# A change to a kernel

A Trainium2 kernel in Tile. Each change is traced through the code before it is run; then its result is given, and at the end why.

## The inputs

From the reference program:

~~~python
D_MODEL = 2048
BATCH = 1
SEQ = 512
DEPTH = 1
GRID_W = 64
CTX_LEN = 256
N_MIXERS = 3
N_MOD = 6
EPS = 1e-6
NEG_INF = -1e30
D_FF = 5632
FFN_CONV = 3
CHUNK = 128
A_WIDTH = 2 * D_MODEL
A_GROUPS = 16
NA_HEADS = 16
NA_HEAD_DIM = D_MODEL // NA_HEADS
NA_KH_MAX = 8
NA_KW = 16
RNN_WIDTH = D_MODEL
RNN_HEADS = 16
RNN_HEAD_DIM = RNN_WIDTH // RNN_HEADS
RNN_CONV = 4
RG_C = 8.0
N_A_LAYERS = (DEPTH + N_MIXERS - 1) // N_MIXERS
N_B_LAYERS = (DEPTH + N_MIXERS - 2) // N_MIXERS
N_C_LAYERS = (DEPTH + N_MIXERS - 3) // N_MIXERS
kernel_name = 'hybrid_interleaved_diffusion_block'
_drawn_inputs = setup_inputs
def setup_inputs(seed: int = 0) -> dict:
    key = jax.random.key(seed)
    ks = iter(jax.random.split(key, 32))
    def nrm(shape, scale):
        return jax.random.normal(next(ks), shape, jnp.float32) * scale
    D = D_MODEL
    nA, nB, nC = N_A_LAYERS, N_B_LAYERS, N_C_LAYERS
    a0 = jax.random.uniform(next(ks), (nC, 2, RNN_WIDTH), jnp.float32, 0.9, 0.999)
    s = a0 ** (1.0 / RG_C)
    c_lam = jnp.log(s) - jnp.log1p(-s)
    return {
        'x': nrm((BATCH, SEQ, D), 1.0),
        'c': nrm((BATCH, D), 1.0),
        'ctx': nrm((BATCH, CTX_LEN, D), 1.0),
        'c_ctx': nrm((D,), 1.0),
        'ada_w': nrm((DEPTH, D, N_MOD * D), D ** -0.5),
        'ada_b': nrm((DEPTH, N_MOD * D), 0.02),
        'norm_g': 1.0 + nrm((DEPTH, 2, D), 0.05),
        'ffn_w_up': nrm((DEPTH, D, 2 * D_FF), D ** -0.5),
        'ffn_conv_w': nrm((DEPTH, FFN_CONV, 2 * D_FF), FFN_CONV ** -0.5),
        'ffn_conv_b': nrm((DEPTH, 2 * D_FF), 0.02),
        'ffn_w_down': nrm((DEPTH, D_FF, D), D_FF ** -0.5),
        'a_w_in': nrm((nA, D, 2 * A_WIDTH), D ** -0.5),
        'a_g_v': 1.0 + nrm((nA, A_WIDTH), 0.05),
        'a_w_s': nrm((nA, A_GROUPS, CHUNK, CHUNK), CHUNK ** -0.5),
        'a_b_s': nrm((nA, A_GROUPS, CHUNK), 0.1),
        'a_w_out': nrm((nA, A_WIDTH, D), A_WIDTH ** -0.5),
        'b_w_qkv': nrm((nB, D, 3 * D), D ** -0.5),
        'b_rpb': nrm((nB, NA_HEADS, 2 * NA_KH_MAX - 1, 2 * NA_KW - 1), 0.2),
        'b_w_out': nrm((nB, D, D), D ** -0.5),
        'c_w_in': nrm((nC, D, 2 * RNN_WIDTH), D ** -0.5),
        'c_conv_w': nrm((nC, RNN_CONV, RNN_WIDTH), RNN_CONV ** -0.5),
        'c_conv_b': nrm((nC, RNN_WIDTH), 0.02),
        'c_w_gate': nrm((nC, 2, 2, RNN_HEADS, RNN_HEAD_DIM, RNN_HEAD_DIM), RNN_HEAD_DIM ** -0.5),
        'c_b_gate': nrm((nC, 2, 2, RNN_HEADS, RNN_HEAD_DIM), 0.1),
        'c_lam': c_lam,
        'c_w_out': nrm((nC, RNN_WIDTH, D), RNN_WIDTH ** -0.5),
        'final_g': 1.0 + nrm((D,), 0.05),
    }
def setup_inputs(seed=0):
    import zlib
    import numpy as np
    out = dict(_drawn_inputs(seed))
    spreads = {}
    factors = {'ffn_conv_b': 5.166}
    for name, (base, spread) in spreads.items():
        noise = np.random.default_rng([zlib.crc32(name.encode()), seed]).standard_normal(out[name].shape)
        drawn = base * np.exp(spread * noise) if base else spread * noise
        out[name] = jnp.asarray(drawn.astype(out[name].dtype))
    for name, factor in factors.items():
        out[name] = (out[name] * factor).astype(out[name].dtype)
    return out
~~~

## The kernel

This version passes the check below.

~~~python
from contextlib import ExitStack
import concourse.bass as bass
import concourse.tile as tile
from concourse import mybir
from concourse.masks import make_identity
F32 = mybir.dt.float32
F32R = mybir.dt.float32r
AF = mybir.ActivationFunctionType
ALU = mybir.AluOpType
P = 128
T = 512
D = 2048
ND = D // P
NT = T // P
AW = 4096
FF = 5632
NFC = FF // 512
EPS = 1e-6
LOOK = 2
HT = T // 2
PACE, HEAD, KEEP = 1.95, -1.0, 8
PIECES = ((1, 0, 1), (2, 0, 1), (3, 0, 1), (0, 0, 2), (1, 1, 2), (2, 1, 3), (3, 1, 3), (4, 1, 4),
          (5, 1, 5), (6, 1, 6), (7, 1, 8), (0, 2, 10), (1, 2, 12), (2, 3, 16), (3, 3, 16), (4, 4, 16),
          (5, 5, 16), (6, 6, 16), (7, 8, 16), (0, 10, 16), (1, 12, 16))
def build(tc, ctx, x, xT, cvec, adaT, ada_b, norm_g, w_in, g_v, w_sT, b_s, w_out,
          w_up, conv, w_down, final_g, outT):
    nc = tc.nc
    PSUM = bass.MemoryType.PSUM
    const = ctx.enter_context(tc.tile_pool(name="const", bufs=1))
    blk = ctx.enter_context(tc.tile_pool(name="blk", bufs=70))
    raw = ctx.enter_context(tc.tile_pool(name="raw", bufs=6))
    wpool = ctx.enter_context(tc.tile_pool(name="wpool", bufs=3))
    tmp = ctx.enter_context(tc.tile_pool(name="tmp", bufs=2))
    spat = ctx.enter_context(tc.tile_pool(name="spat", bufs=1))
    small = ctx.enter_context(tc.tile_pool(name="small", bufs=1))
    ps = ctx.enter_context(tc.tile_pool(name="ps", bufs=8, space=PSUM))
    def blk_t(dt=F32):
        return blk.tile([P, T], dt, tag="b", name="b")
    def tmp_t():
        return tmp.tile([P, T], F32, tag="t", name="t")
    def bank():
        return ps.tile([P, 512], F32, tag="p", name="p")
    def mm(out, lhsT, rhs, first, last):
        nc.tensor.matmul(out, lhsT, rhs, start=first, stop=last)
    def mm3(out, sh, sl, mh, ml, first, last):
        mm(out, sh, mh, first, False)
        mm(out, sh, ml, False, False)
        mm(out, sl, mh, False, last)
    def split(hi, lo, src):
        nc.scalar.activation(hi, src, AF.Copy)
        nc.vector.tensor_sub(lo, src, hi.bitcast(F32))
    ident = const.tile([P, P], F32, name="ident")
    make_identity(nc, ident)
    ones = const.tile([P, P], F32, name="ones")
    nc.vector.memset(ones, 1.0)
    eps = const.tile([P, 1], F32, name="eps")
    nc.vector.memset(eps, EPS)
    ident_r = const.tile([P, P], F32R, name="ident_r")
    nc.scalar.activation(ident_r, ident, AF.Copy)
    m = const.tile([P, 96], F32, name="m")
    m2 = const.tile([P, 2, 96], F32, name="m2")
    A = const.tile([P, 2, ND], F32, name="A")
    ssv = const.tile([P, NT, 8], F32, name="ssv")
    ssx = const.tile([P, NT, 4], F32, name="ssx")
    rv = const.tile([P, NT], F32, name="rv")
    state = {}
    def load_cb():
        c4 = blk_t()[0:4, :]
        nc.sync.dma_start(out=c4, in_=cvec.rearrange("o (j i) -> (o j) i", i=T))
        nc.scalar.activation(c4, c4, AF.Silu)
        ch, cl = blk_t(F32R)[0:4, :], blk_t(F32R)[0:4, :]
        split(ch, cl, c4)
        cb = spat.tile([P, D], F32, tag="s", name="cb")
        banks = [bank() for _ in range(4)]
        for a in range(4):
            sel = ident_r[0:4, a:a + 1].to_broadcast([4, P])
            mm(banks[a], sel, ch, True, False)
            mm(banks[a], sel, cl, False, True)
        state["cb"] = cb
        return [lambda a=a: nc.scalar.activation(cb[:, a * T:(a + 1) * T], banks[a], AF.Copy) for a in range(4)]
    def reload_cb():
        cb = spat.tile([P, D], F32, tag="s", name="cb")
        nc.sync.dma_start(out=cb, in_=cvec.to_broadcast([P, D]))
        nc.scalar.activation(cb, cb, AF.Silu)
        state["cb"] = cb
    def wload(src3, a, w):
        r = raw.tile([P, 1024], F32, tag="r", name="r")[:, :a * w]
        nc.sync.dma_start(out=r.rearrange("p (a w) -> p a w", a=a), in_=src3)
        return r
    def wsplit(src):
        w = src.shape[-1]
        h = wpool.tile([P, 1024], F32R, tag="h", name="wh")[:, :w]
        l = wpool.tile([P, 1024], F32R, tag="l", name="wl")[:, :w]
        split(h, l, src)
        return h, l
    def ada_load(j):
        return [wload(adaT[j * P:(j + 1) * P, b * 1024:(b + 1) * 1024].unsqueeze(1), 1, 1024) for b in range(2)]
    def ada_dot(j, b, r):
        nc.vector.scalar_tensor_tensor(r[b], r[b], 1.0, state["cb"][:, b * 1024:(b + 1) * 1024],
                                       op0=ALU.mult, op1=ALU.mult, accum_out=m2[:, b, j:j + 1])
    def finish_ada(js):
        nc.vector.tensor_add(m[:, js], m2[:, 0, js], m2[:, 1, js])
        nc.vector.tensor_add(m[:, js], m[:, js], bvec[:, js])
    def scale_col(i, d):
        j = (1 + 3 * i) * ND + d
        nc.vector.scalar_tensor_tensor(A[:, i, d:d + 1], m[:, j:j + 1], 1.0, ng[:, i, d:d + 1],
                                       op0=ALU.add, op1=ALU.mult)
    def rstd_cols(ss, n, w, out=None):
        def st():
            return small.tile([P, NT], F32, tag="st", name="st", bufs=6)[:, :w]
        s, v, r = st(), st(), st()
        out = r if out is None else out
        nc.scalar.activation(s, ss, AF.Sqrt, bias=eps[:, 0:1], scale=1.0 / n)
        nc.vector.tensor_scalar(v, ss, 1.0 / n, EPS, op0=ALU.mult, op1=ALU.add)
        nc.vector.reciprocal(r, s)
        nc.vector.scalar_tensor_tensor(s, r, -0.5, r, op0=ALU.mult, op1=ALU.mult)
        nc.vector.tensor_mul(s, s, v)
        nc.vector.scalar_tensor_tensor(out, s, 1.5, r, op0=ALU.add, op1=ALU.mult)
        return out
    def sum_cols(tiles, w):
        p = bank()
        for n in range(w):
            ts = slice(n * P, (n + 1) * P)
            for i, t in enumerate(tiles):
                mm(p[:, n:n + 1], t[:, ts], ones[:, 0:1], i == 0, i == len(tiles) - 1)
        return p[:, :w]
    def spread(r, w):
        p = bank()
        for n in range(w):
            mm(p[:, n * P:(n + 1) * P], r[:, n:n + 1].to_broadcast([P, P]), ident, True, True)
        return p[:, :w * P]
    def norm_out(i, src, d):
        t = tmp_t()
        j = 3 * i * ND + d
        nc.scalar.activation(t, src, AF.Identity, bias=m[:, j:j + 1], scale=A[:, i, d:d + 1])
        hi, lo = blk_t(F32R), blk_t(F32R)
        split(hi, lo, t)
        return hi, lo
    first = len(nc.cur_bb.bb.instructions)
    cb_copies = load_cb()
    bvec = const.tile([P, 96], F32, name="bvec")
    ng = const.tile([P, 2, ND], F32, name="ng")
    xt = {}
    def x_load(n):
        for q in range(4):
            xt[n, q] = blk_t()
            nc.sync.dma_start(out=xt[n, q], in_=x[n * P:(n + 1) * P, q * T:(q + 1) * T])
    x_load(0)
    ada_next = [ada_load(0), ada_load(ND)]
    nc.sync.dma_start(out=bvec, in_=ada_b)
    nc.sync.dma_start(out=ng, in_=norm_g)
    w0 = [wload(w_in[0:P, AW + c:AW + c + 1024].unsqueeze(1), 1, 1024) for c in (2048, 3072)]
    for n in range(1, NT):
        x_load(n)
    rx = [None] * NT
    nh, nl = [None] * ND, [None] * ND
    def x_squares(n, q):
        j = tmp_t()
        if n > 1 or q % 2:
            nc.vector.scalar_tensor_tensor(j, xt[n, q], 1.0, xt[n, q], op0=ALU.mult, op1=ALU.mult,
                                           accum_out=ssx[:, n, q:q + 1])
        else:
            nc.scalar.activation(j, xt[n, q], AF.Square, accum_out=ssx[:, n, q:q + 1])
    def scale_x(n, q):
        nc.vector.tensor_scalar(xt[n, q], xt[n, q], rx[n], None, op0=ALU.mult)
    def x_rstd(n):
        ssum = small.tile([P, 1], F32, tag="ss1", name="ss1")
        nc.vector.tensor_reduce(ssum, ssx[:, n, :], axis=mybir.AxisListType.X, op=ALU.add)
        r = small.tile([P, 1], F32, tag="rx", name="rx", bufs=NT)
        rx[n] = rstd_cols(ssum, D, 1, r)
        scale_x(n, 0)
    def turn(p, n, d):
        nc.tensor.transpose(p, xt[n, d // 4][:, (d % 4) * P:(d % 4 + 1) * P], ident)
    def mod_cols(d):
        finish_ada(slice(d, ND + d + 1, ND))
        scale_col(0, d)
    for q in range(4):
        x_squares(0, q)
        cb_copies[q]()
    x_rstd(0)
    nh[0], nl[0] = blk_t(F32R), blk_t(F32R)
    vb, turned = {}, {}
    def x_turn(n):
        turned[n] = bank()[:, :P]
        turn(turned[n], n, 0)
    def x_norm(n):
        ns = slice(n * P, (n + 1) * P)
        t = tmp_t()[:, :P]
        nc.scalar.activation(t, turned[n], AF.Identity, bias=m[:, 0:1], scale=A[:, 0, 0:1])
        split(nh[0][:, ns], nl[0][:, ns], t)
    x_turn(0)
    for j in (0, ND):
        for b in range(2):
            ada_dot(j, b, ada_next[j // ND])
    mod_cols(0)
    w0s = [[wpool.tile([P, 1024], F32R, tag=k, name="w" + k) for k in "hl"] for _ in range(2)]
    def w0_split(c):
        cs = slice((c % 2) * T, (c % 2 + 1) * T)
        split(w0s[c // 2][0][:, cs], w0s[c // 2][1][:, cs], w0[c // 2][:, cs])
    w0_split(0)
    x_norm(0)
    w0_split(1)
    for q in range(4):
        x_squares(1, q)
    w0_split(2)
    w0_split(3)
    fresh = []
    def x_evac():
        while fresh:
            n, cg, p = fresh.pop(0)
            vb[n, cg] = blk_t()
            nc.scalar.activation(vb[n, cg], p, AF.Copy)
    for n in range(NT):
        ns = slice(n * P, (n + 1) * P)
        more = n + 1 < NT
        if more:
            x_rstd(n + 1)
            if n + 2 < NT:
                for q in range(4):
                    x_squares(n + 2, q)
        done = []
        for c in range(4):
            if more and n and c == 2:
                x_turn(n + 1)
            h, l = w0s[c // 2]
            cs = slice((c % 2) * T, (c % 2 + 1) * T)
            p = bank()
            mm3(p, nh[0][:, ns], nl[0][:, ns], h[:, cs], l[:, cs], True, True)
            done.append((n, 4 + c, p))
        if more and not n:
            x_turn(1)
        fresh += done
        if n == 0:
            x_evac()
        if more:
            x_norm(n + 1)
            x_evac()
    def produce_steps(d):
        def load():
            ada_next[:] = [ada_load(d), ada_load(ND + d)]
        def dot(i, b):
            return lambda: ada_dot(i * ND + d, b, ada_next[i])
        def make():
            mod_cols(d)
            p = bank()
            for n in range(NT):
                turn(p[:, n * P:(n + 1) * P], n, d)
            nh[d], nl[d] = norm_out(0, p, d)
        def scales(d=d):
            for n in range(NT):
                scale_x(n, d // 4 + 1)
        steps = [dot(0, 0), dot(0, 1), dot(1, 0), dot(1, 1), make]
        if d % 4 == 2 and d < 12:
            steps.append(scales)
        return load, steps
    gv = const.tile([P, AW // P], F32, name="gv")
    cw = const.tile([P, 4, 2 * FF // P], F32, name="cw")
    fg = const.tile([P, ND], F32, name="fg")
    def late_consts():
        nc.sync.dma_start(out=gv, in_=g_v)
        nc.sync.dma_start(out=cw, in_=conv)
        nc.sync.dma_start(out=fg, in_=final_g)
    deferred = []
    def pop(k=1):
        for _ in range(k):
            if deferred:
                deferred.pop(0)()
    units = []
    def v_evac(n, cg, p, first, last):
        def f():
            if first:
                vb[n, cg] = blk_t()
                nc.scalar.activation(vb[n, cg], p, AF.Copy)
                return
            b = vb[n, cg]
            nc.vector.tensor_add(b, p, b)
            if last:
                nc.scalar.activation(b, b, AF.Gelu_apprx_tanh)
                j = tmp_t()
                nc.vector.scalar_tensor_tensor(j, b, 1.0, b, op0=ALU.mult, op1=ALU.mult,
                                               accum_out=ssv[:, n, cg:cg + 1])
        return f
    def v_prep(cg, k0, k1, kk, a):
        def f():
            return wsplit(wload(w_in[kk * P:(kk + a) * P, AW + cg * 512:AW + (cg + 1) * 512]
                                .rearrange("(a p) c -> p a c", p=P), a, 512))
        return f
    def v_comp(cg, k0, k1, kk, a):
        def f(w):
            h, l = w
            while any(nh[k] is None for k in range(kk, kk + a)):
                step()
            if kk == k0:
                state["vp"] = [bank() for _ in range(NT)]
            for n in range(NT):
                ts = slice(n * P, (n + 1) * P)
                for i in range(a):
                    k = kk + i
                    cs = slice(i * 512, (i + 1) * 512)
                    mm3(state["vp"][n], nh[k][:, ts], nl[k][:, ts], h[:, cs], l[:, cs],
                        k == k0, k == k1 - 1)
            if kk + a == k1:
                for n in range(NT):
                    deferred.append(v_evac(n, cg, state["vp"][n], k0 == 0, k1 == ND))
                pop(4)
        return f
    steps = []
    def step():
        steps.pop(0)()
    for d in range(1, ND):
        load, st = produce_steps(d)
        steps += [load] + st
    all_steps = len(steps)
    widths = []
    V0 = None
    for cg, k0, k1 in PIECES:
        if (cg, k0) == (3, 3):
            V0 = len(units)
        for kk in range(k0, k1, 2):
            a = min(2, k1 - kk)
            widths.append(a)
            units.append((v_prep(cg, k0, k1, kk, a), v_comp(cg, k0, k1, kk, a), None))
    V1 = len(units)
    def half_prep(src, k2):
        def f():
            return wsplit(wload(src(k2).rearrange("(a p) c -> p a c", p=P), 2, 512))
        return f
    yt = [None] * 32
    def rv_make():
        ss = small.tile([P, NT], F32, tag="ss", name="ss")
        nc.vector.tensor_reduce(ss, ssv, axis=mybir.AxisListType.X, op=ALU.add)
        rstd_cols(ss, AW, NT, rv)
    def sp_load(cg):
        wst = small.tile([P, 2, P], F32, tag="wst", name="wst")
        nc.sync.dma_start(out=wst, in_=w_sT[:, 2 * cg:2 * cg + 2, :])
        bst = small.tile([P, 2, P], F32, tag="bst", name="bst")
        nc.sync.dma_start(out=bst, in_=b_s[:, 2 * cg:2 * cg + 2, :].to_broadcast([P, 2, P]))
        state["wst"], state["bst"] = wst, bst
    def sp_prep(cg, c4):
        if cg == 0 and c4 == 0:
            state["sp"] = spat.tile([P, D], F32R, tag="s", name="sp")
        sp = state["sp"]
        s2, vh, vl = sp[:, :2 * P], sp[:, T:2 * T], sp[:, 2 * T:3 * T]
        if c4 % 2 == 0:
            split(s2[:, :P], s2[:, P:], state["wst"][:, c4 // 2, :])
        for n in range(NT):
            ns = slice(n * P, (n + 1) * P)
            v = vb[n, cg][:, c4 * P:(c4 + 1) * P]
            nc.scalar.activation(vh[:, ns], v, AF.Copy, scale=rv[:, n:n + 1])
            nc.vector.scalar_tensor_tensor(vl[:, ns], v, rv[:, n:n + 1], vh[:, ns].bitcast(F32),
                                           op0=ALU.mult, op1=ALU.subtract)
    def sp_comp(cg, c4):
        sp = state["sp"]
        s2, vh, vl = sp[:, :2 * P], sp[:, T:2 * T], sp[:, 2 * T:3 * T]
        gt = blk_t()
        gcol = gv[:, cg * 4 + c4:cg * 4 + c4 + 1]
        for b in range(2):
            p = bank()
            for n in (2 * b, 2 * b + 1):
                ns = slice(n * P, (n + 1) * P)
                o = p[:, (n % 2) * 2 * P:(n % 2 + 1) * 2 * P]
                mm(o, vh[:, ns], s2, True, False)
                mm(o, vl[:, ns], s2, False, True)
            p4 = p.rearrange("p (n a q) -> p n a q", n=2, a=2)
            g3 = gt[:, b * 2 * P:(b + 1) * 2 * P].rearrange("p (n q) -> p n q", n=2)
            nc.vector.scalar_tensor_tensor(
                g3, p4[:, :, 0, :], gcol, state["bst"][:, c4 // 2:c4 // 2 + 1, :].to_broadcast([P, 2, P]),
                op0=ALU.mult, op1=ALU.add)
            nc.vector.scalar_tensor_tensor(g3, p4[:, :, 1, :], gcol, g3, op0=ALU.mult, op1=ALU.add)
        state["gate", cg, c4] = gt
    def u_evac(cg, c4, p):
        def f():
            u = tmp_t()
            nc.scalar.activation(u, p, AF.Gelu_apprx_tanh)
            gt = state["gate", cg, c4]
            nc.vector.tensor_mul(gt, u, gt)
            yt[cg * 4 + c4] = gt
        return f
    def u_comp(cg, k2):
        def f(w):
            h, l = w
            if k2 == 0:
                if cg == 0:
                    pop(9)
                    rv_make()
                sp_load(cg)
                state["up"] = [bank() for _ in range(4)]
            if 3 <= k2 < 7:
                sp_comp(cg, k2 - 3)
            for c4 in range(4):
                for a in range(2):
                    k = 2 * k2 + a
                    cs = slice(a * 512 + c4 * P, a * 512 + (c4 + 1) * P)
                    mm3(state["up"][c4], h[:, cs], l[:, cs], nh[k], nl[k], k == 0, k == ND - 1)
            if k2 == ND // 2 - 1:
                for c4 in range(4):
                    deferred.append(u_evac(cg, c4, state["up"][c4]))
        return f
    for cg in range(8):
        src = lambda k2, cg=cg: w_in[k2 * 256:(k2 + 1) * 256, cg * 512:(cg + 1) * 512]
        for k2 in range(ND // 2):
            after = (lambda cg=cg, k2=k2: sp_prep(cg, k2 - 2)) if 2 <= k2 < 6 else None
            units.append((half_prep(src, k2), u_comp(cg, k2), after))
    O0 = len(units)
    ht = [None] * ND
    sacc = {}
    def sq_acc(key, d, ts=slice(0, T)):
        sq = (blk_t() if d == ND - 1 else tmp_t())[:, ts]
        nc.scalar.activation(sq, ht[d][:, ts], AF.Square)
        if key not in sacc:
            sacc[key] = blk_t()
            nc.vector.tensor_copy(sacc[key][:, ts], sq)
        elif d == ND - 1:
            sacc[key, ts.start] = sq
        else:
            nc.vector.tensor_add(sacc[key][:, ts], sacc[key][:, ts], sq)
    KH = 28
    def o_add(d, p, ts=slice(0, T)):
        nc.vector.scalar_tensor_tensor(ht[d][:, ts], p, m[:, 2 * ND + d:2 * ND + d + 1], ht[d][:, ts],
                                       op0=ALU.mult, op1=ALU.add)
    def y_split(k):
        yh, yl = blk_t(F32R), blk_t(F32R)
        split(yh, yl, yt[k])
        return yh, yl
    def o_wload(ps_, k):
        return wload(w_out[k * P:(k + 1) * P, ps_ * 1024:(ps_ + 1) * 1024].unsqueeze(1), 1, 1024)
    def o_prep(ps_, k):
        def f():
            w = o_wload(ps_, k)
            if k == 20:
                for d in range(ps_ * 8, ps_ * 8 + 8):
                    ht[d] = blk_t()
                    nc.sync.dma_start(out=ht[d], in_=xT[d * P:(d + 1) * P, :])
            return y_split(k) + wsplit(w)
        return f
    def o_comp(ps_, k):
        k1 = KH if ps_ else 32
        def f(w):
            yh, yl, h, l = w
            if k == 0:
                state["op"] = [bank() for _ in range(8)]
            for i in range(8):
                cs = slice(i * P, (i + 1) * P)
                mm3(state["op"][i], h[:, cs], l[:, cs], yh, yl, k == 0, k == k1 - 1)
            if k == k1 - 1:
                for i in range(8):
                    o_add(ps_ * 8 + i, state["op"][i])
                    if ps_ == 0:
                        deferred.append(lambda d=i: sq_acc("2", d))
        return f
    held = {}
    def o_hold(k):
        def f():
            w = o_wload(1, k)
            y = y_split(k)
            hl = []
            for c in range(2):
                h, l = blk_t(F32R), blk_t(F32R)
                split(h, l, w[:, c * T:(c + 1) * T])
                hl.append((h, l))
            held[k] = y, hl
        return f
    def half(th):
        return slice(th * HT, (th + 1) * HT)
    def oh_comp(th, i):
        def f(w):
            ts = half(th)
            p = bank()[:, ts]
            for k in range(KH, 32):
                (yh, yl), hl = held[k]
                h, l = hl[i // 4]
                cs = slice((i % 4) * P, (i % 4 + 1) * P)
                mm3(p, h[:, cs], l[:, cs], yh[:, ts], yl[:, ts], k == KH, k == 31)
            o_add(8 + i, p, ts)
            sq_acc("2", 8 + i, ts)
            if th == 1:
                if i == 1:
                    n_sum(0)
                if i == 3:
                    n_spread(0)
                pop(2)
        return f
    for k in range(32):
        units.append((o_prep(0, k), o_comp(0, k), None))
    for k in range(KH):
        units.append((o_prep(1, k), o_comp(1, k), o_hold(k + 4) if k >= KH - 4 else None))
    for th in range(2):
        for i in range(8):
            units.append((lambda: None, oh_comp(th, i), None))
    n2h, n2l = [None] * ND, [None] * ND
    nstat, n2r = {}, {}
    made = [0, 0]
    def n_sum(th):
        ts = half(th)
        nstat[th] = rstd_cols(sum_cols([sacc["2"][:, ts], sacc["2", ts.start]], 2), D, 2)
    def n_tile(th, d):
        ts = half(th)
        def f():
            if th == 0:
                scale_col(1, d)
                n2h[d], n2l[d] = blk_t(F32R), blk_t(F32R)
            t = tmp_t()[:, :HT]
            nc.vector.tensor_mul(t, n2r[th], ht[d][:, ts])
            j = 3 * ND + d
            nc.scalar.activation(t, t, AF.Identity, bias=m[:, j:j + 1], scale=A[:, 1, d:d + 1])
            split(n2h[d][:, ts], n2l[d][:, ts], t)
            made[th] += 1
        return f
    def n_spread(th):
        n2r[th] = spread(nstat[th], 2)
        for d in range(ND):
            deferred.append(n_tile(th, d))
    gated = {}
    def conv_evac(fc, i, vpart, p):
        ct = vpart * (FF // P) + fc * 4 + i
        def f():
            t = blk_t() if not vpart else tmp_t()
            nc.scalar.activation(t, p, AF.Identity, bias=cw[:, 3, ct:ct + 1], scale=cw[:, 1, ct:ct + 1])
            nc.vector.scalar_tensor_tensor(t[:, 1:], p[:, :T - 1], cw[:, 0, ct:ct + 1], t[:, 1:],
                                           op0=ALU.mult, op1=ALU.add)
            nc.vector.scalar_tensor_tensor(t[:, :T - 1], p[:, 1:], cw[:, 2, ct:ct + 1], t[:, :T - 1],
                                           op0=ALU.mult, op1=ALU.add)
            if not vpart:
                nc.scalar.activation(t, t, AF.Silu)
                state["g", fc, i] = t
            else:
                nc.vector.tensor_mul(t, t, state["g", fc, i])
                gh, gl = blk_t(F32R), blk_t(F32R)
                split(gh, gl, t)
                gated[fc, i] = (gh, gl)
        return f
    def f_comp(fc, vpart, k2):
        def f(w):
            h, l = w
            if k2 == 0:
                state["fp"] = [bank() for _ in range(4)]
            for i in range(4):
                for a in range(2):
                    k = 2 * k2 + a
                    cs = slice(a * 512 + i * P, a * 512 + (i + 1) * P)
                    mm3(state["fp"][i], h[:, cs], l[:, cs], n2h[k], n2l[k], k == 0, k == ND - 1)
            if k2 == ND // 2 - 1:
                for i in range(4):
                    deferred.append(conv_evac(fc, i, vpart, state["fp"][i]))
        return f
    def f0_comp(th, k2):
        def f(w):
            h, l = w
            ts = half(th)
            if th == 0 and k2 == 0:
                state["fp"] = [bank() for _ in range(4)]
            while made[th] < 2 * k2 + 2:
                pop()
            for i in range(4):
                for a in range(2):
                    k = 2 * k2 + a
                    cs = slice(a * 512 + i * P, a * 512 + (i + 1) * P)
                    mm3(state["fp"][i][:, ts], h[:, cs], l[:, cs], n2h[k][:, ts], n2l[k][:, ts],
                        k == 0, k == ND - 1)
            if th == 0 and k2 == 1:
                n_sum(1)
            if th == 0 and k2 == 3:
                n_spread(1)
            pop(2)
            if th == 1 and k2 == ND // 2 - 1:
                for i in range(4):
                    deferred.append(conv_evac(0, i, 0, state["fp"][i]))
        return f
    def d_evac(fc, d, p):
        def f():
            nc.vector.scalar_tensor_tensor(ht[d], p, m[:, 5 * ND + d:5 * ND + d + 1], ht[d],
                                           op0=ALU.mult, op1=ALU.add)
        return f
    def d_load(fc, q):
        dg, a = q // 2, q % 2
        r0 = fc * 512 + a * 256
        return wload(w_down[r0:r0 + 256, dg * 512:(dg + 1) * 512].rearrange("(a p) c -> p a c", p=P), 2, 512)
    def d_prep(fc, q):
        return lambda: wsplit(d_load(fc, q))
    def need_gated(fc):
        while any((fc, i) not in gated for i in range(4)):
            pop()
    def d_comp(fc, q):
        def f(w):
            h, l = w
            need_gated(fc)
            if q % 2 == 0:
                state["dp"] = [bank() for _ in range(4)]
            for i in range(4):
                for a in range(2):
                    cs = slice(a * 512 + i * P, a * 512 + (i + 1) * P)
                    k = q % 2 * 2 + a
                    mm3(state["dp"][i], h[:, cs], l[:, cs], *gated[fc, k], k == 0, k == 3)
                if q % 2:
                    deferred.append(d_evac(fc, q // 2 * 4 + i, state["dp"][i]))
            pop(1)
        return f
    last_w = {}
    def e_prep(q):
        def f():
            w = d_load(NFC - 1, q)
            for a in range(2):
                h, l = blk_t(F32R), blk_t(F32R)
                split(h, l, w[:, a * 512:(a + 1) * 512])
                last_w[q // 2, q % 2 * 2 + a] = (h, l)
        return f
    def e_evac(th, d, p):
        ts = half(th)
        def f():
            nc.vector.scalar_tensor_tensor(ht[d][:, ts], p[:, :HT], m[:, 5 * ND + d:5 * ND + d + 1],
                                           ht[d][:, ts], op0=ALU.mult, op1=ALU.add)
            sq_acc("3", d, ts) if th == 0 or d else sq_first(ts)
            nc.scalar.activation(ht[d][:, ts], ht[d][:, ts], AF.Copy, scale=fg[:, d:d + 1])
        return f
    def sq_first(ts):
        sq = tmp_t()[:, ts]
        nc.scalar.activation(sq, ht[0][:, ts], AF.Square)
        nc.vector.tensor_copy(sacc["3"][:, ts], sq)
    def fin_stats(th):
        ts = half(th)
        state["fin", th] = rstd_cols(sum_cols([sacc["3"][:, ts], sacc["3", ts.start]], 2), D, 2)
    def fin_out(th):
        ts = half(th)
        r = spread(state["fin", th], 2)
        rs = blk_t()[:, :HT]
        nc.scalar.activation(rs, r, AF.Copy)
        for g in range(4):
            o = raw.tile([P, 4, HT], F32, tag="r", name="r")
            for a in range(4):
                h = ht[4 * g + a][:, ts]
                if a == 3:
                    nc.gpsimd.tensor_mul(o[:, a, :], h, rs)
                else:
                    nc.vector.tensor_mul(o[:, a, :], h, r)
            nc.sync.dma_start(out=outT[g * 512:(g + 1) * 512, ts].rearrange("(a p) t -> p a t", p=P), in_=o)
    def e_comp(th, q):
        def f(w):
            need_gated(NFC - 1)
            ts = half(th)
            for d in (2 * q, 2 * q + 1):
                p = bank()
                for a in range(4):
                    h, l = last_w[d // 4, a]
                    cs = slice((d % 4) * P, (d % 4 + 1) * P)
                    gh, gl = gated[NFC - 1, a]
                    mm3(p[:, :HT], h[:, cs], l[:, cs], gh[:, ts], gl[:, ts], a == 0, a == 3)
                deferred.append(e_evac(th, d, p))
            pop(2)
            if th == 1 and q == 2:
                fin_stats(0)
            if th == 1 and q == 4:
                fin_out(0)
        return f
    def up_units(fc):
        for vpart in range(2):
            c0 = vpart * FF + fc * 512
            src = lambda k2, c0=c0: w_up[k2 * 256:(k2 + 1) * 256, c0:c0 + 512]
            if fc == 0 and vpart == 0:
                for th in range(2):
                    for k2 in range(ND // 2):
                        units.append((half_prep(src, k2), f0_comp(th, k2), None))
                continue
            for k2 in range(ND // 2):
                units.append((half_prep(src, k2), f_comp(fc, vpart, k2), None))
    up_units(0)
    for fc in range(1, NFC):
        up_units(fc)
        for q in range(8):
            last = fc == NFC - 1
            units.append((d_prep(fc - 1, q), d_comp(fc - 1, q), e_prep(q) if last else None))
    for th in range(2):
        for q in range(8):
            units.append((lambda: None, e_comp(th, q), None))
    def ride(i):
        for lo, hi, j0, cnt in ((V0, V1, 2, 1), (O0, O0 + 54, 3, 3)):
            if lo <= i < hi:
                cnt *= ND
                for j in range((i - lo) * cnt // (hi - lo), (i + 1 - lo) * cnt // (hi - lo)):
                    j += j0 * ND
                    r = ada_load(j)
                    ada_dot(j, 0, r)
                    ada_dot(j, 1, r)
                    if (j + 1) % ND == 0:
                        finish_ada(slice(j + 1 - ND, j + 1))
    ready = {i: units[i][0]() for i in range(LOOK)}
    for _ in range(5):
        step()
    x_evac()
    ktiles = 0
    def keep_order(start, stop):
        prev = {}
        for k, ins in enumerate(nc.cur_bb.bb.instructions[start:], start):
            if ins.engine in prev:
                tc.add_manual_dep(ins, prev[ins.engine].name, mybir.DependencyInfo(
                    mybir.DependencyClass.NoSync, mybir.DependencyReason.DATA), reason="order of the start")
            if k < stop:
                prev[ins.engine] = ins
    for i, (_, comp, after) in enumerate(units):
        if i == KEEP:
            keep = len(nc.cur_bb.bb.instructions)
        if i == KEEP + 20:
            keep_order(first, keep)
        if i == 14:
            late_consts()
        if i == O0:
            reload_cb()
        comp(ready.pop(i))
        pop(1)
        if after:
            after()
        ride(i)
        if steps:
            ktiles += widths[i]
            while steps and all_steps - len(steps) < PACE * (ktiles - HEAD):
                step()
        if i + LOOK < len(units):
            ready[i + LOOK] = units[i + LOOK][0]()
    while deferred:
        pop()
    fin_stats(1)
    fin_out(1)
def kernel(**inputs):
    import numpy as np
    import concourse.bacc as bacc
    from concourse.bass_utils import run_bass_kernel_spmd as run
    def cols(a):
        a = np.asarray(a)
        return np.ascontiguousarray(np.moveaxis(a.reshape(a.shape[:-1] + (-1, P)), -1, 0))
    i = {k: np.asarray(v) for k, v in inputs.items()}
    ins = {
        "x": i["x"][0],
        "xT": i["x"][0].T,
        "c": i["c"],
        "adaT": i["ada_w"][0].T,
        "ada_b": cols(i["ada_b"][0]),
        "norm_g": cols(i["norm_g"][0]),
        "w_in": i["a_w_in"][0],
        "g_v": cols(i["a_g_v"][0]),
        "w_sT": np.transpose(i["a_w_s"][0], (2, 0, 1)),
        "b_s": i["a_b_s"],
        "w_out": i["a_w_out"][0],
        "w_up": i["ffn_w_up"][0],
        "conv": np.concatenate([cols(i["ffn_conv_w"][0]), cols(i["ffn_conv_b"])], axis=1),
        "w_down": i["ffn_w_down"][0],
        "final_g": cols(i["final_g"]),
    }
    nc = bacc.Bacc("TRN2", target_bir_lowering=False, num_devices=1)
    arrays, args = {}, []
    for name, a in ins.items():
        a = np.ascontiguousarray(a)
        arrays[f"in_{name}"] = a
        args.append(nc.dram_tensor(f"in_{name}", a.shape, mybir.dt.from_np(a.dtype), kind="ExternalInput").ap())
    args.append(nc.dram_tensor("out_T", (D, T), F32, kind="ExternalOutput").ap())
    with tile.TileContext(nc) as tc, ExitStack() as ctx:
        build(tc, ctx, *args)
    r = run(nc, [arrays], core_ids=[0])
    return np.ascontiguousarray(r.results[0]["out_T"].T)[None]
~~~

## The check

Each version is built for the chip and then run in the instruction-level simulator with its race detector on. The run must end, and the outputs must be finite and agree with the reference within bounds. A version can fail by a data race, a semaphore race, a deadlock, NaN or inf, wrong values, a read of memory that it has not written, or a refusal by the build. The simulator fills memory that was never written with NaN and refuses most reads of bytes that still belong to an earlier tile. Tile gives a tile its slot at its first write; tiles of one tag take their slots in the order in which the code first writes them, while other ready work may be reordered; a deadlock over slots is found when the kernel is built.

## Change 1, to the kernel above

~~~diff
--- before.py
+++ after.py
@@ -18,10 +18,10 @@
 EPS = 1e-6
 LOOK = 2
 HT = T // 2
-PACE, HEAD, KEEP = 1.95, -1.0, 8
+PACE, HEAD, KEEP = 1.7, -1.0, 8
 PIECES = ((1, 0, 1), (2, 0, 1), (3, 0, 1), (0, 0, 2), (1, 1, 2), (2, 1, 3), (3, 1, 3), (4, 1, 4),
-          (5, 1, 5), (6, 1, 6), (7, 1, 8), (0, 2, 10), (1, 2, 12), (2, 3, 16), (3, 3, 16), (4, 4, 16),
-          (5, 5, 16), (6, 6, 16), (7, 8, 16), (0, 10, 16), (1, 12, 16))
+          (5, 1, 5), (6, 1, 6), (7, 1, 7), (0, 2, 9), (1, 2, 11), (2, 3, 13), (3, 3, 16), (4, 4, 16),
+          (5, 5, 16), (6, 6, 16), (7, 7, 16), (0, 9, 16), (1, 11, 16), (2, 13, 16))
 def build(tc, ctx, x, xT, cvec, adaT, ada_b, norm_g, w_in, g_v, w_sT, b_s, w_out,
           w_up, conv, w_down, final_g, outT):
     nc = tc.nc
@@ -155,8 +155,8 @@
     rx = [None] * NT
     nh, nl = [None] * ND, [None] * ND
     def x_squares(n, q):
-        j = tmp_t()
-        if n > 1 or q % 2:
+        j = blk_t()
+        if q % 2:
             nc.vector.scalar_tensor_tensor(j, xt[n, q], 1.0, xt[n, q], op0=ALU.mult, op1=ALU.mult,
                                            accum_out=ssx[:, n, q:q + 1])
         else:
@@ -185,7 +185,7 @@
         turn(turned[n], n, 0)
     def x_norm(n):
         ns = slice(n * P, (n + 1) * P)
-        t = tmp_t()[:, :P]
+        t = blk_t()[:, :P]
         nc.scalar.activation(t, turned[n], AF.Identity, bias=m[:, 0:1], scale=A[:, 0, 0:1])
         split(nh[0][:, ns], nl[0][:, ns], t)
     x_turn(0)
@@ -193,10 +193,9 @@
         for b in range(2):
             ada_dot(j, b, ada_next[j // ND])
     mod_cols(0)
-    w0s = [[wpool.tile([P, 1024], F32R, tag=k, name="w" + k) for k in "hl"] for _ in range(2)]
+    w0s = [[blk_t(F32R) for _ in range(2)] for _ in range(4)]
     def w0_split(c):
-        cs = slice((c % 2) * T, (c % 2 + 1) * T)
-        split(w0s[c // 2][0][:, cs], w0s[c // 2][1][:, cs], w0[c // 2][:, cs])
+        split(*w0s[c], w0[c // 2][:, (c % 2) * T:(c % 2 + 1) * T])
     w0_split(0)
     x_norm(0)
     w0_split(1)
@@ -210,11 +209,20 @@
             n, cg, p = fresh.pop(0)
             vb[n, cg] = blk_t()
             nc.scalar.activation(vb[n, cg], p, AF.Copy)
+    def v_prep(cg, k0, k1, kk, a):
+        def f():
+            return wsplit(wload(w_in[kk * P:(kk + a) * P, AW + cg * 512:AW + (cg + 1) * 512]
+                                .rearrange("(a p) c -> p a c", p=P), a, 512))
+        return f
+    ready = {}
     for n in range(NT):
         ns = slice(n * P, (n + 1) * P)
         more = n + 1 < NT
         if more:
             x_rstd(n + 1)
+            if n == 2:
+                for i in range(LOOK):
+                    ready[i] = v_prep(*PIECES[i], 0, 1)()
             if n + 2 < NT:
                 for q in range(4):
                     x_squares(n + 2, q)
@@ -222,10 +230,8 @@
         for c in range(4):
             if more and n and c == 2:
                 x_turn(n + 1)
-            h, l = w0s[c // 2]
-            cs = slice((c % 2) * T, (c % 2 + 1) * T)
             p = bank()
-            mm3(p, nh[0][:, ns], nl[0][:, ns], h[:, cs], l[:, cs], True, True)
+            mm3(p, nh[0][:, ns], nl[0][:, ns], *w0s[c], True, True)
             done.append((n, 4 + c, p))
         if more and not n:
             x_turn(1)
@@ -248,7 +254,8 @@
             nh[d], nl[d] = norm_out(0, p, d)
         def scales(d=d):
             for n in range(NT):
-                scale_x(n, d // 4 + 1)
+                t = xt[n, d // 4 + 1]
+                nc.scalar.activation(t, t, AF.Copy, scale=rx[n])
         steps = [dot(0, 0), dot(0, 1), dot(1, 0), dot(1, 1), make]
         if d % 4 == 2 and d < 12:
             steps.append(scales)
@@ -279,11 +286,6 @@
                 j = tmp_t()
                 nc.vector.scalar_tensor_tensor(j, b, 1.0, b, op0=ALU.mult, op1=ALU.mult,
                                                accum_out=ssv[:, n, cg:cg + 1])
-        return f
-    def v_prep(cg, k0, k1, kk, a):
-        def f():
-            return wsplit(wload(w_in[kk * P:(kk + a) * P, AW + cg * 512:AW + (cg + 1) * 512]
-                                .rearrange("(a p) c -> p a c", p=P), a, 512))
         return f
     def v_comp(cg, k0, k1, kk, a):
         def f(w):
@@ -682,7 +684,6 @@
                     ada_dot(j, 1, r)
                     if (j + 1) % ND == 0:
                         finish_ada(slice(j + 1 - ND, j + 1))
-    ready = {i: units[i][0]() for i in range(LOOK)}
     for _ in range(5):
         step()
     x_evac()
~~~

### Trace

**Step 1. The hunks in order.**
- Constants: `PACE` goes from 1.95 to 1.7. `PIECES` gets new k ranges and one more entry, for cg 2.
- `x_squares`: scratch `j` moves from tag "t" to tag "b". Even q now always goes to ScalarE.
- `x_norm`: `t` moves to tag "b".
- `w0s`: four pairs of `blk_t(F32R)` [128, 512] replace two pairs of [128, 1024] in `wpool`. `w0_split` follows.
- `v_prep` is defined earlier. `ready[0]` and `ready[1]` are filled at n == 2 of the start loop.
- The matmuls of the start read `*w0s[c]`.
- `scales`: ScalarE Copy with `scale=rx[n]` replaces a VectorE multiply.
- The old `v_prep` and the old `ready` line are removed.

**Step 2. Do the new PIECES still cover every k once?** cg 0: 0-2, 2-9, 9-16. cg 1: 0-1, 1-2, 2-11, 11-16. cg 2: 0-1, 1-3, 3-13, 13-16. cg 3: 0-1, 1-3, 3-16. For cg 4 to 7, k = 0 is done in the start, because `done.append((n, 4 + c, p))` feeds `vb`. Then 4: 1-4, 4-16; 5: 1-5, 5-16; 6: 1-6, 6-16; 7: 1-7, 7-16. Each cg has exactly one piece with `k1 == ND`, and it is the last one, so the Gelu and `ssv` are written once, after the full sum. Coverage is exact.

**Step 3. Does any piece add to `vb` before it exists?** `v_evac` with `first` false does `nc.vector.tensor_add(b, p, b)`. For cg 0 to 3 the pieces with k0 = 0 are the first four entries. For cg 4 to 7, n = 0 to 2 are evacuated inside the loop. n = 3 stays in `fresh` until the `x_evac()` after five steps, which precedes unit 0. The first use of `vb[3, 4]` comes with piece (4,1,4). All are written first.

**Step 4. Unit indices, pacing and ride.** `(cg, k0) == (3, 3)` still appears once, so `V0` is set. `ride` telescopes `(i - lo) * cnt // (hi - lo)` over any unit count, so all 16 columns j = 32..47 are done, and `finish_ada(slice(32, 48))` follows the last. Steps number 15·6 + 3 = 93. The V ktiles total 4·16 + 4·15 = 124, and 1.7·(124 + 1) = 212 exceeds 93, so steps end inside the V units and `widths[i]` is never read out of range. A unit that needs an unmade `nh[k]` calls `step()` itself. The u phase therefore finds all 16 `nh`.

**Step 5. Do the early `ready` entries match units 0 and 1?** `v_prep(*PIECES[i], 0, 1)` gives (1,0,1,0,1) and (2,0,1,0,1), which is kk = 0, a = 1. Units 0 and 1 are built with kk = 0 and a = min(2, 1) = 1. At n == 2 `more` is true (3 < 4), so the entries are filled. `ready.pop(i)` finds 0 and 1, and `ready[i + LOOK]` fills 2 onward. The loop variable i is reassigned later and captured by nothing here.

**Step 6. Slots of `raw` and `wpool`.** Raw first writes: four ada tiles, two `w0` tiles, then the two early loads as the 7th and 8th of six slots. They take slots of ada tiles, whose `ada_dot` was issued before the loop. Next, `produce_steps(1)` loads four, while the early two and both `w0` tiles have already had their splits in program order. During ride at most 4 held + 2 = 6 are live, which fits. In `wpool` the start no longer uses "h" and "l"; the two early pairs plus the third are three of three, and pair i has its last reader in `comp(i)` before pair i + 2 + 1 is written. There is no cycle.

**Step 7. Can tag "b" with 70 slots deadlock?** The start allocates c4, ch, cl (3), xt (16), j (16), nh0/nl0 (2), t (4), w0s (8), vb (16): 65 in all, so not one slot must be reused there. Later, w0s has its last reader at n = 3, j has no reader, and t ends with its split. What persists is vb, nh/nl and the unreleased xt. After four pieces vb = 32. With nh made to d the count is at most 32 + 2(d+1) + the xt quarters still read: d = 3: 32 + 8 + 16 = 56; d = 7: 32 + 16 + 12 = 60; d = 11: 64; d = 15: 32 + 32 + 4 = 68. That stays at or below 70, and every releasing instruction precedes in code. The pace cannot raise it, since the xt release depends on d alone. In the u phase, 64 + 4 gates = 68 before cg 0's vb are freed after `sp_prep(0, 3)`. It fits.

`keep_order` links each engine's instructions only in program order, so it adds no backward edge.

**Step 8. PSUM banks.** In the start loop there are four `p` plus one `turned`, and the evacuations are as before. A V piece holds four, and `pop(4)` drains them right after it ends because `deferred` is empty otherwise; `make` adds one. Five of eight is the peak of the start and the V phase, counted in code order. Completion ordering is by Tile's tracked dependencies.

**Step 9. Are the new operands legal and initialised?** `split(*w0s[c], ...)` gives hi by ScalarE and lo by VectorE, both over the full [128, 512], before the matmul reads them; c = 0..3 are all split before the loop. The slice `(c % 2) * T` of `w0[c // 2]` selects cg 4 + c, as `done` expects. `x_squares` writes `ssx[:, n, q:q+1]` by accumulator, all four q, before `x_rstd(n)` reduces them: n = 2 is issued at loop n = 0 and used at n = 1; n = 3 at 1 and 2.

**Step 10. Is the ScalarE scale right?** `nc.scalar.activation(t, t, AF.Copy, scale=rx[n])` takes a [128, 1] fp32 operand. The Trainium skill's ScalarE page says scale may be a per-partition pointer, and `sp_prep` uses Copy with `scale=rv[:, n:n + 1]`. Here `rx[n]` is the unsliced tile; tiles are handed to instructions unsliced elsewhere (`ident`, and this very `rx[n]` as a VectorE scalar), so its shape fits. It is written by `rstd_cols(ssum, D, 1, r)` in a tag with `bufs=NT`, so four stay alive. In-place elementwise over the same address is sound. `scales` runs at d = 2, 6, 10 for quarters 1, 2, 3, ahead of `make(4)`, `make(8)`, `make(12)`, and after the unscaled squares. Each quarter is scaled once.

**Step 11. Weighing.** No fault was found. The riskiest new access is the 24 extra start tiles together with w0s in tag "b", closed by 65 first writes there and a later peak of at most 68 under `bufs=70`. A small doubt is left over the unsliced `scale=rx[n]`. The forecast is that the version passes.

Verdict before the run: it passes the check (chance of passing: 91 in 100).

### Result

The version passed the check.

## Why change 1 passed

A near version deadlocked:

~~~text
DeadlockException: Deadlock detected!
Tile wst_3460 (needed by I-3461, InstDMACopy from kernel.py::340) is waiting for a slot of tag 'wst' (without tag= or offset=, a tile's tag is its name) of pool 'small' (bufs=1); all of that tag's slots are held by wst_3112.
Tile bst_3462 (needed by I-3463, InstDMACopy from kernel.py::342) is waiting for a slot of tag 'bst' (without tag= or offset=, a tile's tag is its name) of pool 'small' (bufs=1); all of that tag's slots are held by bst_3114.
Tile sp_3204 (needed by I-3205, InstActivation from kernel.py::50) is waiting for a slot of tag 's' of pool 'spat' (bufs=1); all of that tag's slots are held by cb_103.
[cut]
~~~

From that version to this one:

~~~diff
--- before.py
+++ after.py
@@ -194,8 +194,7 @@
             ada_dot(j, b, ada_next[j // ND])
     mod_cols(0)
-    w0s = [[wpool.tile([P, 1024], F32R, tag=k, name="w" + k) for k in "hl"] for _ in range(2)]
+    w0s = [[blk_t(F32R) for _ in range(2)] for _ in range(4)]
     def w0_split(c):
-        cs = slice((c % 2) * T, (c % 2 + 1) * T)
-        split(w0s[c // 2][0][:, cs], w0s[c // 2][1][:, cs], w0[c // 2][:, cs])
+        split(*w0s[c], w0[c // 2][:, (c % 2) * T:(c % 2 + 1) * T])
     w0_split(0)
     x_norm(0)
@@ -232,8 +231,6 @@
             if more and n and c == 2:
                 x_turn(n + 1)
-            h, l = w0s[c // 2]
-            cs = slice((c % 2) * T, (c % 2 + 1) * T)
             p = bank()
-            mm3(p, nh[0][:, ns], nl[0][:, ns], h[:, cs], l[:, cs], True, True)
+            mm3(p, nh[0][:, ns], nl[0][:, ns], *w0s[c], True, True)
             done.append((n, 4 + c, p))
         if more and not n:
~~~

The riskiest place is the early `ready[i] = v_prep(*PIECES[i], 0, 1)()` at n == 2, written before the matmuls of n = 2 and 3. `w0s = [[blk_t(F32R) for _ in range(2)] for _ in range(4)]` keeps it right: the start takes no "h" or "l" slot, so both early pairs fit in the three of `wpool`.

The near version differs only there. Its `w0s` held two of three slots per tag; early pair 0 took the third, and pair 1 needed one back. The first of those is free only after the n = 3 matmuls. They need `x_norm(3)`, whose ScalarE work comes after pair 1's split in the code. `keep_order` links each engine's instructions in code order up to unit 8, so `x_norm(3)` could not overtake. That closes the cycle; the rule is slot at first write, plus those links in the code.

The printed message lists `wst`, `bst` and `sp` waiting on `wst_3112`, `bst_3114` and `cb_103`, likely later casualties of the stalled queues; the "h"/"l" wait is likely in the cut part. In the kernel before the change, `ready` was filled after the loop, behind every reader of `w0s`.

On a chip. No chip run of this version is shown, and a pass in the simulator leaves that open.

The trace in hindsight. The forecast was right. Step 6 decided it: "In `wpool` the start no longer uses "h" and "l"", though it does not trace what `keep_order` would do to a full tag.

Step 7's "65 in all" holds: 3 + 16 + 16 + 2 + 4 + 8 + 16 is 65, within the 70 slots; the c4, ch, cl, `j` and `t` tiles free early, leaving 42 long-lived. Step 7 is false in "64 + 4 gates = 68": `sp_prep(0, 3)` follows `sp_comp(0, 2)`, so three gates, 67. Step 11 is false in "24 extra start tiles": 16 + 4 + 8 is 28. The 68 at d = 15 holds as an upper bound.

The result settles the doubt over `scale=rx[n]` for the checker.

To carry over. When a prefetch is moved ahead of the last readers of tiles in the same tag, count that tag's slots at the new place, and check whether forced per-engine order puts the work those readers need behind the prefetch's first write.
